# A change to a kernel

A Trainium2 kernel in Tile. Each change is traced through the code before it is run; then its result is given, and at the end why.

## The inputs

From the reference program:

~~~python
D_MODEL = 1024
BATCH = 1
SEQ = 1024
DEPTH = 2
DEC_BATCH = 1
DEC_SEQ = 32
PAST_LEN = 256
CHUNK = 64
N_A = DEPTH // 2
N_B = DEPTH - N_A
POOL_WINDOWS = (2, 4, 8, 16)
POOL_GROUP = D_MODEL // 8
POOL_WIDTH = 4 * POOL_GROUP
POOL_HIST = max(POOL_WINDOWS) - 1
N_DIFF_HEADS = 4
DIFF_HEAD_DIM = D_MODEL // 16
DIFF_V_DIM = 2 * DIFF_HEAD_DIM
DIFF_Q_WIDTH = N_DIFF_HEADS * 2 * DIFF_HEAD_DIM
DIFF_OUT_WIDTH = N_DIFF_HEADS * DIFF_V_DIM
N_MEM = 256
N_MEM_HEADS = 4
MEM_HEAD_DIM = D_MODEL // 8
MEM_WIDTH = N_MEM_HEADS * MEM_HEAD_DIM
MIX_IN = POOL_WIDTH + MEM_WIDTH
MIX_OUT = POOL_WIDTH + MEM_WIDTH
D_FF = 4 * D_MODEL
Q_BLOCK = 128
EPS = 1e-6
kernel_name = "yoco_pool_diffattn_streaming_step"
_drawn_inputs = setup_inputs
def setup_inputs(seed: int = 0) -> dict:
    key = jax.random.key(seed)
    ks = iter(jax.random.split(key, 32))
    f32 = jnp.float32
    nrm = lambda shape, s=1.0: jax.random.normal(next(ks), shape, f32) * s
    gain = lambda shape: 1.0 + 0.05 * jax.random.normal(next(ks), shape, f32)
    return {
        "x_prompt": nrm((BATCH, SEQ, D_MODEL)),
        "x_sample": nrm((DEC_BATCH, DEC_SEQ, D_MODEL)),
        "mem_prompt": nrm((BATCH, N_MEM, D_MODEL)),
        "cache_k": nrm((DEC_BATCH, PAST_LEN, N_DIFF_HEADS, DIFF_V_DIM)),
        "cache_v": nrm((DEC_BATCH, PAST_LEN, N_DIFF_HEADS, DIFF_V_DIM)),
        "cache_mem_k": nrm((DEPTH, DEC_BATCH, N_MEM, N_MEM_HEADS, MEM_HEAD_DIM)),
        "cache_mem_v": nrm((DEPTH, DEC_BATCH, N_MEM, N_MEM_HEADS, MEM_HEAD_DIM)),
        "state_pool": nrm((N_A, DEC_BATCH, POOL_HIST, POOL_WIDTH)),
        "g_attn": gain((DEPTH, D_MODEL)),
        "w_in": nrm((DEPTH, D_MODEL, MIX_IN), D_MODEL ** -0.5),
        "w_out": nrm((DEPTH, MIX_OUT, D_MODEL), MIX_OUT ** -0.5),
        "g_mem": gain((DEPTH, D_MODEL)),
        "w_mem_kv": nrm((DEPTH, D_MODEL, 2 * MEM_WIDTH), D_MODEL ** -0.5),
        "g_ffn": gain((DEPTH, D_MODEL)),
        "w_ff1": nrm((DEPTH, D_MODEL, D_FF), D_MODEL ** -0.5),
        "w_ff2": nrm((DEPTH, D_FF, D_MODEL), D_FF ** -0.5),
        "w_pool": nrm((N_A, 4, POOL_GROUP, POOL_GROUP), POOL_GROUP ** -0.5),
        "pool_scale": gain((N_A, POOL_WIDTH)),
        "lambda_qk": nrm((N_B, 4, DIFF_HEAD_DIM), 0.1),
        "g_subln": gain((N_B, DIFF_V_DIM)),
        "g_kv": gain((D_MODEL,)),
        "w_kv": nrm((D_MODEL, 2 * N_DIFF_HEADS * DIFF_V_DIM), D_MODEL ** -0.5),
        "g_final": gain((D_MODEL,)),
    }
def setup_inputs(seed=0):
    import zlib
    import numpy as np
    out = dict(_drawn_inputs(seed))
    spreads = {}
    factors = {'g_subln': 4.257}
    for name, (base, spread) in spreads.items():
        noise = np.random.default_rng([zlib.crc32(name.encode()), seed]).standard_normal(out[name].shape)
        drawn = base * np.exp(spread * noise) if base else spread * noise
        out[name] = __import__('jax').numpy.asarray(drawn.astype(out[name].dtype))
    for name, factor in factors.items():
        out[name] = (out[name] * factor).astype(out[name].dtype)
    return out
~~~

## The kernel

This version passes the check below. Parts that the changes do not touch are left out, as marked.

~~~python
import math
from contextlib import ExitStack
import numpy as np
import concourse.bass as bass
import concourse.tile as tile
from concourse import mybir
F32 = mybir.dt.float32
F32R = mybir.dt.float32r
AF = mybir.ActivationFunctionType
ALU = mybir.AluOpType
AX = mybir.AxisListType
D = 1024
SEQ = 1024
NS = 32
NT = SEQ + NS
GW = 352
NG = 3
C = 8
# ... lines 19 to 26 left out
NRAW = 6
# ... lines 28 to 34 left out
class Kern:
    def __init__(self, ctx, tc, t):
        self.ctx, self.tc, self.nc, self.t = ctx, tc, tc.nc, t
    def mm3(self, ps, ah, al, bh, bl, first, last, more=False):
        mm = self.nc.tensor.matmul
        mm(ps, lhsT=ah, rhs=bh, start=first, stop=False, skip_group_check=more)
        mm(ps, lhsT=ah, rhs=bl, start=False, stop=False, skip_group_check=more)
        self.last_mm = mm(ps, lhsT=al, rhs=bh, start=False, stop=last, skip_group_check=more)
    def split(self, hi, lo, src, lo_eng=None):
        self.nc.scalar.copy(hi, src)
        (lo_eng or self.nc.vector).tensor_tensor(lo, src, hi.bitcast(F32), ALU.subtract)
# ... lines 46 to 70 left out
    def raw_tile(self, src):
        raw = self.wpool.tile([128, 4, 128], F32, tag="wraw", name="wraw", bufs=NRAW)
        self.nc.sync.dma_start(raw.rearrange("p a b -> p (a b)"), src)
        return raw
    def weight_load(self):
# ... lines 76 to 78 left out
        if w is None:
            self.wstop = True
        else:
            self.wraw.append(([self.raw_tile(w[0][:, 512 * a:512 * a + 512]) for a in range(2)],) + w[1:])
    def part(self, src, eng):
# ... lines 84 to 86 left out
        self.nc.scalar.copy(hi, src)
        eng.tensor_tensor(lo, src, hi.bitcast(F32), ALU.subtract)
        return hi, lo
    def weight_split(self):
        nc = self.nc
        if not self.wraw:
            self.weight_load()
        if not self.wraw:
            return
        raws, gcol, eng = self.wraw.pop(0)
        if gcol is not None:
            for a, raw in enumerate(raws):
                g = self.gains[:, gcol + 4 * a:gcol + 4 * a + 4].unsqueeze(2).broadcast_to([128, 4, 128])
                nc.gpsimd.tensor_tensor(raw, raw, g, ALU.mult)
        self.wready.append([self.part(raw, eng) for raw in raws])
    def weight(self):
        while len(self.wready) < 1 + self.ahead:
            n = len(self.wready)
            self.weight_split()
            if len(self.wready) == n:
                break
        return self.wready.pop(0)
    def dense(self, ps, W, g, turn=False):
        steps = self.g_dense(ps, W, g)
        with self.tc.issue_after(self.last_mm.ins) if turn else ExitStack():
            next(steps)
        for _ in steps:
            pass
    def g_dense(self, ps, W, g, chunks=range(C)):
        for c in chunks:
            hi, lo = W[c // 4]
            self.mm3(ps, hi[:, c % 4, :], lo[:, c % 4, :], self.xh[g][:, c, :], self.xl[g][:, c, :],
                     c == 0, c == C - 1)
            yield 0.45
        if chunks[-1] == C - 1:
            self.tick()
    def stile(self):
# ... lines 124 to 132 stand in the diff
        return self.psum.tile([128, 512], F32, tag="dn", name="dn", bufs=2)
    def sctile(self):
        return self.psum.tile([128, 1024], F32, tag="sc", name="sc", bufs=2)
    def alloc_x(self, g):
        h = self.xpool.tile([128, C, GW], F32R, tag=f"xh{g}", name=f"xh{g}")
        l = self.xpool.tile([128, C, GW], F32R, tag=f"xl{g}", name=f"xl{g}")
        self.xh[g], self.xl[g] = h, l
    def after(self, tiles, fn):
        self.pend.append([tiles, fn])
    def tick(self):
        due = [x for x in self.pend if x[0] <= 1]
        self.pend = [[n - 1, fn] for n, fn in self.pend if n > 1]
        for _, fn in due:
            fn()
    def sumsq_add(self, acc, x, first, pool, N=GW, tag="sq", eng=None):
# ... lines 148 to 153 left out
        (eng or nc.vector).tensor_tensor(acc, acc, sq, ALU.add)
    def rstd(self, acc, n, r, pool=None, tile=None, out=False):
        nc = self.nc
        N = r.shape[-1]
        ps = (tile or self.stile)()[:, :N]
        acc = acc if isinstance(acc, list) else [acc]
        for i, part in enumerate(acc):
            nc.tensor.matmul(ps, lhsT=self.ones, rhs=part, start=i == 0, stop=i == len(acc) - 1)
        y = (pool or self.base).tile([128, N], F32, tag="rs_y", name="rs_y", bufs=1)
        nc.scalar.activation(y, ps, AF.Ln, bias=self.epsc, scale=1.0 / n)
        nc.scalar.activation(y, y, AF.Exp, scale=-0.5)
        nc.scalar.activation(r, y, AF.Square)
        nc.vector.scalar_tensor_tensor(r, ps, n * EPS, r, ALU.add, ALU.mult)
        nc.vector.tensor_scalar(r, r, -0.5 / n, 1.5, ALU.mult, ALU.add)
# ... lines 168 to 172 left out
    def take(self, x, g, c, gcol=None, pool=(1, 3, 5)):
        h, lo = self.xh[g][:, c, :], self.xl[g][:, c, :]
        if gcol is None:
            self.split(h, lo, x, self.nc.gpsimd if c in pool else self.nc.vector)
            return
        gain = self.gains[:, gcol + c:gcol + c + 1]
        self.nc.scalar.mul(h, x, gain)
        self.nc.vector.scalar_tensor_tensor(lo, x, gain, h.bitcast(F32), ALU.mult, ALU.subtract)
    def setup(self):
        nc, t, ctx, tc = self.nc, self.t, self.ctx, self.tc
        self.done = set()
        self.pu, self.pend, self.last_exp, self.last_add = {}, [], None, None
        self.wlist, self.wraw, self.wready, self.ahead, self.wstop = self.weights(), [], [], 1, False
        self.base = ctx.enter_context(tc.tile_pool(name="base", bufs=1))
        self.dram = ctx.enter_context(tc.tile_pool(name="dram", bufs=1, space=bass.MemoryType.DRAM))
        self.wpool = ctx.enter_context(tc.tile_pool(name="wpool", bufs=1))
        self.wdest = self.wpool, NW
        self.xpool = ctx.enter_context(tc.tile_pool(name="xpool", bufs=1))
        self.xh, self.xl, self.rs = [None] * NG, [None] * NG, [None] * NG
# ... lines 192 to 199 left out
        self.oscr = [[self.dram.tile([128, NT], F32, name=f"oscr{l}{c}") for c in range(8)] for l in range(2)]
        self.xscr = [self.dram.tile([128, C, GW], F32, name=f"xscr{g}") for g in range(NG)]
    def setup_late(self, b):
# ... lines 203 to 206 left out
        self.claim(b, (("os", 512, 2),))
        nc.sync.dma_start(self.dists, t["dists"])
        for i in range(0, 1152, 384):
            dt = b.tile([128, 384], F32, tag="os", name="dt", bufs=2)
# ... lines 211 to 214 left out
        lq = b.tile([128, 388], F32, tag="os", name="lq", bufs=2)
# ... lines 216 to 220 left out
        nc.vector.tensor_reduce(sm, pr, AX.X, ALU.add)
# ... lines 222 to 224 left out
        nc.vector.tensor_scalar(self.lam, ex[:, 0:1], ex[:, 1:2], LAM_INIT, ALU.subtract, ALU.add)
        self.gsub = b.tile([128, 1], F32, name="gsub")
        nc.vector.tensor_scalar(self.gsub, self.gains[:, GSUB:GSUB + 1], 1.0 - LAM_INIT, None, ALU.mult)
    def mem_load(self, p):
        self.mx = p.tile([128, C, 256], F32, name="memx", tag="memx")
        self.nc.sync.dma_start(self.mx, self.t["mem"])
    def mem_rstd(self, p):
        self.mr = p.tile([128, 256], F32, tag="mr", name="mr")
        acc = p.tile([128, 256], F32, tag="mks", name="macc", bufs=2)
        for c in range(C):
            self.sumsq_add(acc, self.mx[:, c, :], c == 0, p, 256, "mvs", self.nc.gpsimd)
        self.rstd(acc, D, self.mr)
    def mem_gain(self, l, p):
        for _ in self.mem_gains(l, p):
            pass
    def mem_gains(self, l, p):
        nc = self.nc
        self.mh = p.tile([128, C, 256], F32R, tag="mh", name="mh")
        self.ml = p.tile([128, C, 256], F32R, tag="ml", name="ml")
        for c in range(C):
# ... lines 245 to 253 left out
    def mem_kv(self, l, j, p):
        nc, t = self.nc, self.t
        W = self.weight()
        ps = self.dntile()[:, :256]
        for c in range(C):
            hi, lo = W[c // 4]
            self.mm3(ps, hi[:, c % 4, :], lo[:, c % 4, :], self.mh[:, c, :], self.ml[:, c, :], c == 0, c == C - 1)
# ... lines 261 to 269 left out
    def mem_v(self, l, j, s, p):
        nc, t = self.nc, self.t
        pt = self.dntile()[:, :256]
# ... lines 273 to 275 left out
        nc.scalar.copy(s2.rearrange("p a b -> p (a b)"), pt)
        nc.sync.dma_start(t["mem_v"][l, j - 4], s2)
        nc.sync.dma_start(self.vscr[l][j - 4], s2)
    def mem_project(self, l, h, p, out, qs, gate=()):
        nc = self.nc
        W = self.weight()
        for key in gate:
            yield from self.until(key)
        q = [self.qp.tile([128, 2, 512], F32R, tag="q", name="mq", bufs=self.nq) for a in range(2)]
        for g in range(NG):
            ps = self.dntile()[:, :GW]
            yield from self.g_dense(ps, W, g)
            qf = p.tile([128, GW], F32, tag="qf", name="qf", bufs=2)
            nc.vector.tensor_tensor(qf, ps, self.rs[g], ALU.mult)
            for a, lo, hi in ((0, 0, 512), (1, 512, SEQ)):
                lo, hi = max(lo, g * GW), min(hi, (g + 1) * GW)
                if lo < hi:
                    s = slice(lo - 512 * a, hi - 512 * a)
                    self.split(q[a][:, 0, s], q[a][:, 1, s], qf[:, lo - g * GW:hi - g * GW], nc.gpsimd)
            if g == NG - 1:
                nc.gpsimd.tensor_copy(qs[:, h, :], qf[:, GW - NS:])
        out[h] = q
    def mem_load_kv(self, l, h, p):
# ... lines 299 to 303 left out
        self.split(k[:, 0], k[:, 1], kr)
        vr = p.tile([128, 2, 128], F32, tag="mkr", name="mvr", bufs=1)
        nc.sync.dma_start(vr, self.vscr[l][h])
        self.split(v[:, 0], v[:, 1], vr)
        return k, v
    def mem_scores(self, p, kv, q, key):
        nc = self.nc
        k = kv[0]
        sc = self.sctile()
        for i in range(4):
            qc = slice(128 * i, 128 * i + 128)
# ... lines 315 to 322 left out
        self.done.add(key)
        yield 0.33
    def mem_values(self, l, h, half, p, kv, pr):
        nc = self.nc
        v = kv[1]
        parts = []
        for a in range(2):
            pt = self.mmtile()
            for i in range(4):
                b = 256 * i + 128 * a
                nc.tensor.transpose(pt[:, 128 * i:128 * i + 128], pr[:, b:b + 128], self.ident)
            ph = p.tile([128, 512], F32R, tag="aTh", name="aTh", bufs=2)
            pl = p.tile([128, 512], F32R, tag="aTl", name="aTl", bufs=2)
            self.split(ph, pl, pt)
            parts.append((ph, pl))
            yield 0.6
        po = self.mmtile()
# ... lines 340 to 348 stand in the diff
        vc = self.qp.tile([128, 4, 2, 128], F32, tag="q", name="mvc", bufs=self.nq)
        nc.scalar.dma_start(kc, t["cmk"][l])
# ... lines 351 to 356 stand in the diff
        nc.gpsimd.tensor_scalar(pr, pr, rs[:, 0:1], 1.0, ALU.mult, ALU.mult)
        yield from self.wait(4)
        pt = self.mmtile()[:, :256]
        for a in range(2):
            nc.tensor.transpose(pt[:, 128 * a:128 * a + 128], pr[:, 128 * a:128 * a + 128], self.ident)
        aT = p.tile([128, 256], F32, tag="aTh", name="msT", bufs=2)
        nc.scalar.copy(aT, pt)
        yield from self.wait(2)
        po = self.mmtile()[:, :128]
        for h in range(4):
            for a in range(2):
                b = 128 * a + NS * h
                nc.tensor.matmul(po[:, NS * h:NS * h + NS], lhsT=vc[:, h, a, :], rhs=aT[:, b:b + NS],
# ... lines 370 to 377 stand in the diff
            self.need(fill, qq, h)
            with self.tc.issue_after(self.last_exp.ins) if self.last_exp else ExitStack():
# ... lines 380 to 385 stand in the diff
                yield from self.mem_scores(p, kv, qq[h][half], ("m", l, h, half))
                self.later(3, self.mem_values(l, h, half, p, kv, self.mem_pr))
    def until(self, key):
        while key not in self.done:
            yield None
    def wait(self, w):
        while w > 0:
            yield 1.0
            w -= 1.0
    def drive(self, units, fill, ratio):
        self.queue, self.side, self.round = [], [], 0
        for unit in units:
            while self.step(unit, fill, ratio):
                pass
        idle = iter(())
        while self.queue or self.side:
            self.step(idle, fill, ratio)
    def step(self, unit, fill, ratio):
        w = next(unit, None)
        alive = w is not None
        owed = w or 0.0
        while self.queue and self.queue[0][0] <= self.round:
            t = next(self.queue[0][1], None)
            if t is None:
# ... lines 410 to 413 left out
        for x in list(self.side):
            t = next(x, None)
            if t is None:
# ... lines 417 to 421 left out
        while owed > 0:
            t = next(fill, -1.0)
            if t is None or t < 0:
# ... lines 425 to 427 left out
    def weave(self, main, other):
        for i, w in enumerate(main):
# ... lines 430 to 432 left out
        for _ in other:
            pass
# ... lines 435 to 437 left out
    def later(self, rounds, gen):
        self.queue.append((self.round + rounds, gen))
    def need(self, fill, where, k):
        while k not in where:
            t = next(fill, 0.0)
            assert t is not None or k in where
    def softmax(self, p, sc, P, n, W, scale, tag="pA3"):
        nc = self.nc
        st = p.tile([128, 16], F32, tag="st", name="st", bufs=4)
        pr = p.tile([128, n * W], F32, tag=tag, name="pr", bufs=2)
        nc.vector.tensor_reduce(st[:P, 0:n], sc[:P, :n * W].rearrange("p (a b) -> p a b", a=n), AX.X, ALU.max)
        nc.vector.tensor_scalar(st[:P, 4:4 + n], st[:P, 0:n], -scale, None, ALU.mult)
        for i in range(n):
            s = slice(W * i, W * i + W)
# ... lines 452 to 455 left out
    def pool_tile(self, g):
        nc, t = self.nc, self.t
        U = self.qp.tile([128, 30 + SEQ + NS], F32, tag="q", name="U", bufs=self.nq)
        nc.gpsimd.memset(U[:, 0:15], 0.0)
        if g > 1:
            nc.sync.dma_start(U[:, 15 + SEQ:30 + SEQ], t["hist"][g])
        return U
    def pool_dense(self, W, U, gg):
        ps = self.dntile()[:, :GW]
        yield from self.g_dense(ps, W, gg)
        self.pool_take(ps, U, gg)
    def pool_take(self, ps, U, gg):
        nc = self.nc
        n = min(GW, SEQ - gg * GW)
        nc.vector.tensor_tensor(U[:, 15 + gg * GW:15 + gg * GW + n], ps[:, :n], self.rs[gg][:, :n], ALU.mult)
        if n < GW:
            nc.vector.tensor_tensor(U[:, 30 + SEQ:], ps[:, n:GW], self.rs[gg][:, n:], ALU.mult)
    def pool_project(self, g, p):
        W = self.weight()
        U = self.pool_tile(g)
        for gg in range(NG):
            yield from self.pool_dense(W, U, gg)
        self.pu[g] = U
    def pool_diff(self, g, p, U, out):
        nc, t = self.nc, self.t
        w = 2 << g
        E = 30 + SEQ + NS
        nc.sync.dma_start(t["pool_p"][g], U[:, SEQ:SEQ + 15])
        nc.sync.dma_start(t["pool_s"][g], U[:, SEQ + 15 + NS:])
        yield
        src = U
        for k in range(g + 1):
            lo, sh = (2 << k) - 1, 1 << k
            dst = self.qp.tile([128, E], F32, tag="q", name="S", bufs=self.nq)
            nc.vector.tensor_tensor(dst[:, lo:], src[:, lo:], src[:, lo - sh:E - sh], ALU.add)
# ... lines 491 to 495 left out
        nc.vector.scalar_tensor_tensor(df[:, 15:15 + SEQ], src[:, 15:15 + SEQ], 1.0 / w, U[:, 15:15 + SEQ],
                                       ALU.mult, ALU.subtract)
        yield
        nc.vector.scalar_tensor_tensor(df[:, 30 + SEQ:], src[:, 30 + SEQ:], 1.0 / w, U[:, 30 + SEQ:],
                                       ALU.mult, ALU.subtract)
        nc.vector.tensor_tensor(df[:, 15:14 + w], e[:, :w - 1], U[:, 15:14 + w], ALU.subtract)
# ... lines 502 to 504 left out
        for lo, hi in ((0, 512), (512, SEQ)):
            self.split(dh[:, lo:hi], dl[:, lo:hi], df[:, 15 + lo:15 + hi])
            yield
        self.split(dh[:, SEQ:], dl[:, SEQ:], df[:, 30 + SEQ:])
    def pool_out(self, g, p, d):
# ... lines 510 to 512 left out
        for gg in range(NG):
            s = slice(gg * GW, (gg + 1) * GW)
            ps = self.mmtile()[:, :GW]
            self.mm3(ps, self.wph[:, g, :], self.wpl[:, g, :], dh[:, s], dl[:, s], True, True)
            o = p.tile([128, GW], F32, tag="os", name="po", bufs=2)
            nc.scalar.mul(o, ps, sc)
            nc.sync.dma_start(self.oscr[0][g][:, s], o)
            yield 0.45
    def mix0(self, U, mp):
        nc, t = self.nc, self.t
        with self.tc.tile_pool(name="att0", bufs=1, reuse_waits="tile") as p:
            qs = p.tile([128, 4, NS], F32, name="mqs")
            self.claim(p, (("qf", GW, 2), ("st", 16, 4), ("pA3", 1024, 2), ("aTh", 512, 2), ("aTl", 512, 2),
                           ("mkr", 256, 1), ("mk", 512, 1), ("mv", 512, 1), ("os", 512, 2)))
            self.icnt = p.tile([128, 16], F32, name="icnt")
            nc.sync.dma_start(self.icnt, t["icnt"])
            dd, qq = {}, {}
            wr = p.tile([128, 4, 128], F32, tag="pA3", name="wpr", bufs=2)
            self.wph = mp.tile([128, 4, 128], F32R, tag="wph", name="wph")
            self.wpl = mp.tile([128, 4, 128], F32R, tag="wpl", name="wpl")
            nc.sync.dma_start(wr, t["w_pool"])
            self.split(self.wph, self.wpl, wr)
            self.mem_load(mp)
            self.mix0_drive(p, mp, dd, qq, qs, U)
    def claim(self, p, tags):
        for tag, n, bufs in tags:
            p.tile([128, n], F32, tag=tag, name=tag, bufs=bufs)
    def mix0_drive(self, p, mp, dd, qq, qs, U):
        fill = self.fill0(p, mp, dd, qq, qs, U)
        self.drive([self.mem_unit(0, p, fill, qq, self.mem_sample(0, p, qs))], fill, 1.9)
        for w in fill:
            assert w is not None
    def fill0(self, p, mp, dd, qq, qs, U):
        def kv(*js):
            for j in js:
                yield from self.mem_kv(0, j, mp)
        yield from self.weave(self.pool_project(2, p), self.pool_diff(0, p, U[0], dd))
        yield from self.pool_out(0, p, dd[0])
        yield from self.weave(self.pool_project(3, p), self.mem_parts(mp))
        yield from self.weave(kv(0, 1, 2), self.pool_diff(1, p, U[1], dd))
        yield from self.pool_out(1, p, dd[1])
        yield from self.weave(kv(3, 4, 5), self.pool_diff(2, p, self.pu[2], dd))
        yield from self.pool_out(2, p, dd[2])
        yield from self.weave(kv(6, 7), self.pool_diff(3, p, self.pu[3], dd))
        yield from self.mem_project(0, 0, p, qq, qs)
        yield from self.pool_out(3, p, dd[3])
        yield from self.mem_project(0, 1, p, qq, qs)
        self.mem_gain(1, mp)
        for j in range(4):
# ... lines 562 to 570 stand in the diff
        kst = self.pd.tile([128, NT], F32, tag="kst", name="kst", bufs=1)
        for g in ORDER if h == 0 else range(NG):
            ps = self.dntile()[:, :GW]
            yield from self.g_dense(ps, W, g)
            nc.vector.tensor_tensor(kst[:, g * GW:(g + 1) * GW], ps, self.rs[g], ALU.mult)
        nc.sync.dma_start(t["kT"][h], kst)
        W = self.weight()
        if h:
            yield from self.until(("v", h - 1))
        vst = self.pd.tile([128, NT], F32, tag="vst", name="vst", bufs=1)
        for g in range(NG):
            ps = self.dntile()[:, :GW]
            yield from self.g_dense(ps, W, g)
            nc.vector.tensor_tensor(vst[:, g * GW:(g + 1) * GW], ps, self.rs[g], ALU.mult)
        nc.sync.dma_start(t["vT"][h], vst)
        W = self.weight()
        Q = []
        for g in range(NG):
            ps = self.dntile()[:, :GW]
            yield from self.g_dense(ps, W, g)
# ... lines 591 to 593 left out
            if h:
                yield from self.until(("s", h - 1, (end - 1) // 256))
            while lo < end:
                n = lo // 256
                hi = min(end, 256 * (n + 1))
                s = slice(lo - 256 * n, hi - 256 * n)
                if len(Q) == n:
                    Q.append(self.qp.tile([128, 2, 2, 256], F32R, tag="q", name="Q", bufs=self.nq))
                q = Q[n]
                for c in range(2):
                    b = slice(64 * c, 64 * c + 64)
                    self.split(q[b, c, 0, s], q[b, c, 1, s], qf[b, lo - g * GW:hi - g * GW], nc.gpsimd)
                lo = hi
                if hi == 256 * (n + 1):
                    qd = q.bitcast(F32)
                    for c in range(2):
                        b, o = slice(64 * c, 64 * c + 64), slice(64 - 64 * c, 128 - 64 * c)
                        nc.sync.dma_start(qd[o, c], qd[b, c])
            if g == NG - 1:
                nc.gpsimd.tensor_copy(smp["q"][:, h, :], qf[:, GW - NS:])
        out[h] = {"vst": vst, "kst": kst, "Q": Q}
    def diff_keys(self, h, d, p, smp):
# ... lines 616 to 619 left out
        for a in range(4):
            s = slice(256 * a, 256 * a + 256)
            nc.scalar.copy(KS[0:64, 0, s], kst[0:64, s])
            nc.scalar.copy(KS[64:128, 1, s], kst[64:128, s])
# ... lines 624 to 627 left out
    def diff_vals(self, h, d, p, smp):
# ... lines 629 to 632 left out
        for b in range(2):
            pt = self.mmtile()
# ... lines 635 to 637 left out
            self.split(V[:, 0, 4 * b:4 * b + 4, :].rearrange("p a b -> p (a b)"),
                       V[:, 1, 4 * b:4 * b + 4, :].rearrange("p a b -> p (a b)"), pt)
            yield 0.8
        pt = self.mmtile()
        nc.tensor.transpose(pt[:NS, :128], vst[:, SEQ:], self.ident)
        nc.scalar.copy(smp["v"][:, h, :], pt[:NS, :128])
        self.done.add(("v", h))
        yield 0.3
    def combine(self, p, P, W, p0, p1, r0, lr1):
        nc = self.nc
        nc.scalar.mul(p1[:P, :W], p1[:P, :W], lr1)
        nc.vector.scalar_tensor_tensor(p0[:P, :W], p0[:P, :W], r0, p1[:P, :W], ALU.mult, ALU.subtract)
    def diff_scores(self, h, pair, p, d, A):
# ... lines 651 to 654 left out
        for i in (2 * pair, 2 * pair + 1):
            qc = slice((i % 2) * 128, (i % 2) * 128 + 128)
# ... lines 657 to 659 left out
            for c in range(2):
                tile = self.sctile()
# ... lines 662 to 670 left out
                nc.vector.tensor_reduce(st[:, c:c + 1], sc, AX.X, ALU.max)
# ... lines 672 to 678 left out
                prs.append(pr)
# ... lines 680 to 686 left out
            A.append(prs[0])
            if i % 2:
                self.done.add(("s", h, pair))
            yield 0.33 * (pair + 1)
    def diff_values(self, h, pair, p, d, A):
# ... lines 692 to 694 left out
        po = None
        for kk in range(0, nk + 2, 2):
            if kk:
                if po is None:
                    po = self.mmtile()[:, :256]
                for a in range(2):
                    k = kk - 2 + a
                    self.mm3(po, V[:, 0, k, :], V[:, 1, k, :], ah[:, 256 * a:256 * a + 256],
                             al[:, 256 * a:256 * a + 256], k == 0, k == nk - 1)
            if kk < nk:
                pt = self.mmtile()
# ... lines 706 to 712 left out
                self.split(ah, al, pt)
                yield 0.9
        of = p.tile([128, 256], F32, tag="of", name="of", bufs=2)
        nc.scalar.copy(of, po)
        s = slice(256 * pair, 256 * pair + 256)
        self.side.append(self.subln(p, of, 256, lambda o: nc.sync.dma_start(self.oscr[1][h][:, s], o)))
        yield 0.6
    def subln(self, p, of, n, store):
# ... lines 721 to 725 left out
        self.rstd(sq, 128, r, p, self.mmtile)
# ... lines 727 to 729 left out
    def diff_sample(self, p, smp):
        nc, t = self.nc, self.t
        sc = self.sctile()
# ... lines 733 to 737 left out
        for h in range(4):
            for c in range(2):
                b = slice(64 * c, 64 * c + 64)
                o = sc[NS * h:NS * h + NS, 512 * c:512 * c + 288]
# ... lines 742 to 745 left out
        nc.vector.tensor_tensor(sb.rearrange("p (a b) -> p a b", a=2),
                                sc.rearrange("p (a b) -> p a b", a=2)[:, :, :288],
                                self.dists.unsqueeze(1).broadcast_to([128, 2, 288]), ALU.add)
# ... lines 749 to 752 left out
        pt = self.mmtile()
        for a in range(2):
            nc.tensor.transpose(pt[:, 128 * a:128 * a + 128], pr[:, 128 * a:128 * a + 128], self.ident)
        nc.tensor.transpose(pt[:NS, 256:384], pr[:, 256:288], self.ident)
        aT = p.tile([128, 384], F32, tag="aTh", name="dsT", bufs=2)
        nc.scalar.copy(aT[:, :256], pt[:, :256])
        nc.scalar.copy(aT[:NS, 256:], pt[:NS, 256:384])
        yield from self.wait(2)
        po = self.mmtile()[:, :128]
        for h in range(4):
            o = po[:, NS * h:NS * h + NS]
            for a in range(2):
                b = 128 * a + NS * h
                nc.tensor.matmul(o, lhsT=vc[:, h, a, :], rhs=aT[:, b:b + NS], start=a == 0, stop=False)
            nc.tensor.matmul(o, lhsT=smp["v"][:, h, :], rhs=aT[:NS, 256 + NS * h:256 + NS * h + NS],
                             start=False, stop=True)
        of = p.tile([128, 128], F32, tag="of", name="ofs", bufs=2)
        nc.scalar.copy(of, po)
        yield 0.6
        def store(o):
            for h in range(4):
                nc.sync.dma_start(self.oscr[1][h][:, SEQ:], o[:, NS * h:NS * h + NS])
        yield from self.subln(p, of, 128, store)
    def diff_unit(self, p, fill, dd, smp):
        for h in range(4):
            self.need(fill, dd, h)
# ... lines 779 to 788 left out
        self.side.append(self.diff_sample(p, smp))
    def mix1(self):
        self.nq, self.nmk = 4, 1
        with self.tc.tile_pool(name="attd", bufs=1, reuse_waits="tile") as self.pd, \
                self.tc.tile_pool(name="att1", bufs=1, reuse_waits="tile") as p:
            dd, qq = {}, {}
            self.qp = p
            self.claim(self.pd, (("kst", NT, 1), ("vst", NT, 1), ("ks", 2 * SEQ, 1), ("v", 2 * SEQ, 1), ("pA2", 768, 2),
                                 ("std", 8, 4), ("pad", 672, 1)))
            self.claim(p, (("q", 1024, self.nq), ("qf", GW, 2), ("st", 16, 4), ("pA3", 1024, 2), ("aTh", 512, 2),
                           ("aTl", 512, 2), ("mkr", 256, 1), ("mk", 512, 1), ("pad", 128, 1)))
            self.setup_late(p)
            self.claim(p, (("mv", 512, 1), ("p1", 1024, 1), ("rs_y", 256, 1), ("rs_r", 256, 1), ("sq", 256, 1),
                           ("of", 256, 2)))
            smp = {"q": p.tile([128, 4, NS], F32, name="qsd"), "k": p.tile([128, 4, NS], F32, name="ksd"),
                   "v": p.tile([NS, 4, 128], F32, name="vsd")}
# ... lines 805 to 830 stand in the diff
            for g in range(NG):
                nc.sync.dma_start(x[g][:, 0:3], xin[g][:, 0:3])
            for g in range(NG):
                nc.sync.dma_start(x[g][:, 3:8], xin[g][:, 3:8])
            with self.tc.tile_pool(name=f"out{l}", bufs=1, reuse_waits="tile") as po:
                self.claim(po, (("whi", 512, 2), ("wlo", 512, 2), ("xf", 4 * GW, 4)))
                self.project(l, sp, p, po, x, acc)
            with self.tc.tile_pool(name=f"h2{l}", bufs=1, reuse_waits="tile") as ph:
                self.claim(ph, (("ws", 512, 3),) + tuple((k, GW, 1) for k in ("b11", "b12", "b21", "b22", "g1")))
                self.ff(l, sp, p, ph, x, acc)
    def sum_tile(self, p, g):
        pool = p if g < 2 else self.xpool
# ... lines 843 to 851 stand in the diff
        def added(g, j, ps):
# ... lines 853 to 866 stand in the diff
            W[j] = self.weight()
        for g in range(2):
            for j in range(3, 8):
                ps = self.bank()
                self.dense(ps, W[j], g, True)
                added(g, j, ps)
            if g == 0:
                self.after(1, lambda: self.operands0(l, sp, po, x[0], acc[0]))
        more = self.operands1(l, sp, p, po, x[1], acc[1])
        for n, j in enumerate((3, 4, 5, 6, 7, 0, 1, 2)):
            ps = self.bank()
            self.dense(ps, W[j], 2, True)
            added(2, j, ps)
            if n < 3:
                self.wdest = self.wpool, NW
                W[n] = self.weight()
            if n:
                next(more, None)
        for _ in more:
            pass
# ... lines 887 to 892 left out
    def operand(self, name, pool, tag):
        self.X[name] = pool.tile([128, 2, 4, GW], F32R, tag=tag, name=name)
    def put(self, name, s, src, pool=False):
        self.split(self.X[name][:, 0, s, :], self.X[name][:, 1, s, :], src[:, s, :], self.nc.gpsimd if pool else None)
    def normed(self, l, g, x, half, po):
        out = po.tile([128, 4, GW], F32, tag="xf", name="xf", bufs=4)
        for c in range(0, 4, 2):
            for i in (c, c + 1):
                self.norm(l, g, x, 4 * half + i, out[:, i, :])
            yield out, slice(c, c + 2)
    def operands0(self, l, sp, po, x, acc):
        self.rs[0] = self.rstd(acc, D, self.new_rs(0), out=True)
        self.X, self.x0 = {}, []
        for half, name in enumerate(("B11", "B21")):
            self.operand(name, sp, f"s{half}")
            for out, s in self.normed(l, 0, x, half, po):
                self.put(name, s, out)
            self.x0.append(out)
    def operands1(self, l, sp, p, po, x, acc):
        def sub(out, a, b):
            for s in (slice(0, 2), slice(2, 4)):
# ... lines 914 to 917 left out
        self.operand("B22", sp, "s2")
        for name, tag in (("T1", "xh0"), ("T2", "xl0"), ("T3", "xh1"), ("T4", "xl1")):
            self.operand(name, self.xpool, tag)
        for b22, s in self.normed(l, 1, x, 1, po):
            self.put("B22", s, b22)
        yield
        for b12, s in self.normed(l, 1, x, 0, po):
            pass
# ... lines 926 to 930 left out
    def operands2(self, l, ph, x, acc):
        self.rs[2] = self.rstd(acc, D, self.new_rs(2), out=True)
        yield
        self.alloc_x(2)
        for c in range(C):
            xg = self.norm(l, 2, x, c, ph.tile([128, GW], F32, tag="h2h", name="xf", bufs=5))
            self.split(self.xh[2][:, c, :], self.xl[2][:, c, :], xg, self.nc.gpsimd if c % 2 else None)
            yield
    def ff(self, l, sp, p, ph, x, acc):
        self.l, self.p, self.ph = l, p, ph
        self.at, self.jobs = 0, []
        self.wdest = self.wpool, NW
# ... lines 943 to 951 left out
        self.plan_last(sp)
        self.jobs.sort(key=lambda x: x[0])
        while self.jobs[0][0] < 0:
            self.jobs.pop(0)[1]()
        self.D = [self.dntile()[:, :GW] for _ in range(2)]
        third = self.operands2(l, ph, x[2], acc[2])
        for _ in self.ff1_first():
# ... lines 959 to 962 left out
        for b in range(1, NB):
            for _ in self.ff1(b):
# ... lines 965 to 967 left out
        for _ in second:
            pass
# ... lines 970 to 976 left out
    def job(self, at, fn):
        self.jobs.append((at, fn))
# ... lines 979 to 986 left out
    def plan_weights(self, kind, b, at, loads, sums, parts):
# ... lines 988 to 991 left out
        def add(k):
            S[k] = S[2] if k == 4 else self.ph.tile([128, 4, 128], F32, tag="ws", name="ws", bufs=3)
            x, y, op = ((2, 3, ALU.add), (1, 0, ALU.subtract), (0, 2, ALU.subtract), (1, 2, ALU.subtract))[k - 1]
            x = S[1] if k == 2 else raw(x)
            y = S[2] if k == 4 else raw(y)
            nc.vector.tensor_tensor(S[k], x, y, op)
# ... lines 998 to 1000 left out
        if kind == "a" and b == 0:
            for k in range(4):
                self.job(-20, lambda k=k: self.block(kind, b, k))
            for k in ("A11", "A12", 1, 2, "S1", "S2", 3, 4, "S4", "S3", "A22", "A21"):
                self.job(-10, lambda k=k: add(k) if isinstance(k, int) else part(k))
            return
        for k, o in enumerate(loads):
# ... lines 1008 to 1015 left out
        pool, tag, bufs = {"p1": (self.xpool, "rs0", 1), "u2": (self.xpool, "rs1", 1), "G2": (self.xpool, "rs2", 1),
                           "T4": (self.xpool, "acc2", 1), "u3": (self.p, "acc0", 1), "T1": (self.p, "acc1", 1),
                           "T2": (self.p, "sq", 2), "T3": (self.p, "sq", 2),
                           "G1": (self.ph, "g1", 1) if b % 2 else (self.base, "rs_y", 1)}.get(
            k, (self.ph, k.lower(), 1))
# ... lines 1021 to 1026 left out
    def steps(self, ps, b, a, x, first=True, last=True, more=False):
# ... lines 1028 to 1036 left out
        yield from self.steps(ps, b, a, x, first=False, more=True)
# ... lines 1038 to 1041 left out
    def copy(self, k, ps):
        out = self.role(k)
        self.nc.scalar.copy(out, ps)
        return out
# ... lines 1046 to 1111 left out
    def ff2_pair(self, b, x):
        nc = self.nc
        H = self.H[b]
        X = [self.xtile()[:, :GW] for _ in range(4)]
        def add(g, j, u, ps):
            xj = x[g][:, j + 4 * u, :]
            nc.vector.tensor_tensor(xj, xj, ps, ALU.add)
        def product(ps, a, k, j, first=True, last=True, more=False):
# ... lines 1120 to 1144 left out
        for n, j in ((1, 0), (0, 0), (1, 1), (0, 1), (2, 0), (0, 2), (2, 1), (1, 2), (0, 3), (1, 3), (2, 2), (2, 3)):
# ... lines 1146 to 1154 left out
            add(1, j, 2 - n, Y[j])
# ... lines 1156 to 1159 left out
    def plan_last(self, sp):
        place = []
        def late(k):
            n = len(place) % 4
            t = sp.tile([128, 4, 2, GW], F32R, tag=f"s{len(place) // 4}", name="h2") if n == 0 else place[-1]
            place.append(t)
# ... lines 1166 to 1180 left out
    def ff2_last(self, l, p, x):
        nc = self.nc
        acc = [self.sum_tile(p, g) for g in range(NG)]
        rows = [(b, i) for b in range(NWB, NB) for i in range(2)]
        for g in ORDER:
            if l == 0:
                self.alloc_x(g)
            for j in range(8):
                ps = (self.dntile if j % 2 else self.mmtile)()[:, :GW]
                for n, (b, i) in enumerate(rows):
# ... lines 1191 to 1195 left out
                nc.vector.tensor_tensor(xj, xj, ps, ALU.add)
# ... lines 1197 to 1202 left out
                if l == 0:
                    self.take(xj, g, j, pool=())
# ... lines 1205 to 1216 left out
    def finish(self, l, g, p, x, acc):
# ... lines 1218 to 1220 left out
        if l:
            for c in range(C):
# ... lines 1223 to 1229 left out
    def x_sums(self, g, xg, p):
        acc = p.tile([128, GW], F32, tag="acc", name=f"acc{g}", bufs=3)
        for c in range(C):
            self.sumsq_add(acc, xg[:, c, :], c == 0, p)
        return acc
    def warm(self, p, n):
        w = p.tile([128, 512], F32R, name="warm")
        self.nc.vector.memset(w.bitcast(F32), 1.0)
        ps = self.sctile()[:, 512:]
        for _ in range(n):
            self.nc.tensor.matmul(ps, lhsT=w[:, :128], rhs=w, start=True, stop=True)
    def start(self, U):
        nc, t, tc = self.nc, self.t, self.tc
        with tc.tile_pool(name="pre", bufs=1, reuse_waits="tile") as pre:
            x = [pre.tile([128, C, GW], F32, name=f"x{g}") for g in reversed(range(NG))][::-1]
            W = [[], []]
            raws = []
            src = next(self.wlist)[0]
            for a in range(2):
                raw = self.wpool.tile([128, 4, 128], F32, tag="wraw", name="wraw", bufs=NRAW)
                nc.scalar.dma_start(raw.rearrange("p a b -> p (a b)"), src[:, 512 * a:512 * a + 512])
                raws.append(raw)
# ... lines 1252 to 1259 left out
            for g in range(2):
                nc.sync.dma_start(U[g][:, 15 + SEQ:30 + SEQ], t["hist"][g])
# ... lines 1262 to 1264 left out
            self.alloc_x(0)
            for a in range(2):
                W[0].append(self.part(raws[a], nc.vector))
                for c in range(4 * a, 4 * a + 4):
                    self.take(x[0][:, c, :], 0, c, GA)
            self.weight_split()
            W[1] = self.wready.pop(0)
            banks = [[self.dntile(), self.mmtile()] for _ in range(2)]
            sc = self.sctile()
            banks.append([sc[:, :512], sc[:, 512:]])
            acc = []
            for g in range(NG):
                if g:
                    self.alloc_x(g)
                    for c in range(C):
                        self.take(x[g][:, c, :], g, c, GA)
                for k in range(2):
                    for _ in self.g_dense(banks[g][k][:, :GW], W[k], g):
                        pass
                    if g == NG - 1:
                        self.factors(acc, k, banks, U)
                acc.append(self.x_sums(g, x[g], pre))
            self.factors(acc, 2, banks, U)
    def factors(self, acc, g, banks, U):
        with self.tc.issue_after(self.last_mm.ins):
            self.rstd(acc[g], D, self.new_rs(g))
        for k in range(2):
            self.pool_take(banks[g][k], U[k], g)
# ... lines 1293 to 1312 stand in the diff
    y = np.arange(1152)[None, :] - YOFF
    dtab = -np.abs(pidx - y).astype(np.float32)
    vis = (y // 64) <= (pidx // 64)
    dtab = np.where(vis, dtab, np.float32(-2.0 ** 100)).astype(np.float32)
    dists = -np.abs(PAST + np.arange(NS)[:, None] - np.arange(PAST + NS)[None, :]).astype(np.float32)
    dists = np.concatenate([dists * np.float32(8.0 * s) for s in SLOPES])
    icnt = np.broadcast_to((1.0 / np.arange(1, 17, dtype=np.float32)).astype(np.float32), (128, 16))
    return {"ident": ident, "dtab": dtab, "dists": dists, "icnt": np.ascontiguousarray(icnt)}
def _pack_in(w):
    d, n = w.shape
    return w.reshape(d // 128, 128, n // 128, 128).transpose(2, 1, 0, 3).reshape(n // 128, 128, d)
def _tokens(xp, xs):
    x = np.concatenate([xp[0], xs[0]], axis=0)
    return x.reshape(NG, GW, C, 128).transpose(0, 3, 2, 1)
def _cols(*vs):
    return np.concatenate([np.asarray(v).reshape(-1, 128).T for v in vs], axis=1)
def kernel(**inputs):
# ... lines 1330 to 1334 left out
    arr["mem"] = a["mem_prompt"][0].reshape(256, C, 128).transpose(2, 1, 0)
# ... lines 1336 to 1349 left out
    outs = {"y": (NG, 128, C, GW), "mem_k": (2, 4, 128, 256), "mem_v": (2, 4, 128, 2, 128),
# ... lines 1351 to 1373 left out
~~~

## The check

Each version is built for the chip and then run in the instruction-level simulator with its race detector on. The run must end, and the outputs must be finite and agree with the reference within bounds. A version can fail by a data race, a semaphore race, a deadlock, NaN or inf, wrong values, a read of memory that it has not written, or a refusal by the build. The simulator fills memory that was never written with NaN and refuses most reads of bytes that still belong to an earlier tile. Tile gives a tile its slot at its first write; tiles of one tag take their slots in the order in which the code first writes them, while other ready work may be reordered; a deadlock over slots is found when the kernel is built.

## Change 1, to the kernel above

~~~diff
--- before.py
+++ after.py
@@ -124,9 +124,13 @@
         return self.xtile() if self.xbanks else self.sctile()[:, :512]
     def xtile(self):
         return self.psum.tile([128, 512], F32, tag="xb", name="xb", bufs=4)
-    def banks(self, name, xbanks):
+    def banks(self, xbanks):
+        if self.psum_pool:
+            self.psum_pool.__exit__(None, None, None)
+        self.n_pools += 1
         self.xbanks = xbanks
-        return self.tc.tile_pool(name=name, bufs=1, space=bass.MemoryType.PSUM, reuse_waits="tile")
+        self.psum_pool = self.tc.tile_pool(name=f"ps{self.n_pools}", bufs=1, space=bass.MemoryType.PSUM, reuse_waits="tile")
+        self.psum = self.psum_pool.__enter__()
     def mmtile(self):
         return self.psum.tile([128, 512], F32, tag="mm", name="mm", bufs=2)
     def dntile(self):
@@ -340,9 +344,17 @@
         for a in range(2):
             self.mm3(po, v[:, 0, a], v[:, 1, a], parts[a][0], parts[a][1], a == 0, a == 1)
             yield 0.65
-        o = p.tile([128, 512], F32, tag="os", name="mo", bufs=2)
-        nc.scalar.copy(o, po)
-        nc.sync.dma_start(self.oscr[l][4 + h][:, 512 * half:512 * half + 512], o)
+        if h < 3:
+            o = p.tile([128, 512], F32, tag="os", name="mo", bufs=2)
+            nc.scalar.copy(o, po)
+            nc.sync.dma_start(self.oscr[l][4 + h][:, 512 * half:512 * half + 512], o)
+            self.done.add(("o", l, h, half))
+            return
+        for g in range(NG):
+            a, b = max(512 * half, g * GW), min(512 * half + 512, (g + 1) * GW)
+            if a < b:
+                s = slice(a - g * GW, b - g * GW)
+                self.split(self.xh[g][:, C - 1, s], self.xl[g][:, C - 1, s], po[:, a - 512 * half:b - 512 * half])
     def mem_sample(self, l, p, qs):
         nc, t = self.nc, self.t
         kc = self.qp.tile([128, 4, 256], F32, tag="q", name="mkc", bufs=self.nq)
@@ -351,6 +363,7 @@
         nc.scalar.dma_start(vc, t["cmv"][l])
         yield from self.wait(3)
         sc = self.stile()
+        self.done.add(("m", l, "s"))
         for h in range(4):
             nc.tensor.matmul(sc[NS * h:NS * h + NS, :256], lhsT=qs[:, h, :], rhs=kc[:, h, :], start=True, stop=True)
         pr, rs = self.softmax(p, sc, 128, 1, 256, SC_MEM)
@@ -370,8 +383,11 @@
                                  start=a == 0, stop=a == 1)
         o = p.tile([128, 4, NS], F32, tag="os", name="oss", bufs=2)
         nc.scalar.copy(o.rearrange("p a b -> p (a b)"), po)
-        for h in range(4):
+        for h in range(3):
             nc.sync.dma_start(self.oscr[l][4 + h][:, SEQ:], o[:, h, :])
+        s = slice(GW - NS, GW)
+        self.split(self.xh[2][:, C - 1, s], self.xl[2][:, C - 1, s], o[:, 3, :])
+        self.done.add(("o", l, "s"))
         yield 0.6
     def mem_unit(self, l, p, fill, qq, sample):
         for h in range(4):
@@ -380,6 +396,7 @@
                 kv = self.mem_load_kv(l, h, p)
             self.last_exp = None
             if h == 3:
+                self.need(fill, self.done, ("x", l))
                 self.side.append(sample)
             for half in range(2):
                 yield from self.backlog(2)
@@ -562,9 +579,11 @@
             yield from self.mem_kv(1, j, mp)
         yield from self.mem_project(0, 2, p, qq, qs)
         yield from self.mem_project(0, 3, p, qq, qs, [("m", 0, 0, 1)])
+        self.new_x(0)
         for j in range(4, 8):
             yield from self.mem_kv(1, j, mp)
         self.tick()
+        yield from self.open_tiles(0)
     def diff_project(self, h, p, out, smp):
         nc, t = self.nc, self.t
         W = self.weight()
@@ -805,26 +824,49 @@
             qs = p.tile([128, 4, NS], F32, name="mqs")
             fill = self.fill1(p, dd, qq, smp, qs)
             self.drive([self.diff_unit(p, fill, dd, smp), self.mem_unit(1, p, fill, qq, self.mem_sample(1, p, qs))], fill, 0.8)
+            for w in fill:
+                assert w is not None
     def fill1(self, p, dd, qq, smp, qs):
         for h in range(4):
             yield from self.diff_project(h, p, dd, smp)
         gates = [[("s", 3, 1)], [("s", 3, 3)], [("m", 1, 0, 1)], [("m", 1, 1, 1)]]
         for h in range(4):
             yield from self.mem_project(1, h, p, qq, qs, gates[h])
+        self.new_x(1)
+        yield from self.open_tiles(1)
+    def new_x(self, l):
+        for g in range(NG):
+            self.alloc_x(g)
+        self.done.add(("x", l))
+    def open_tiles(self, l):
+        W = self.W = {}
+        self.open = []
+        for c in range(C - 1):
+            if c > 3:
+                for key in (("o", l, c - 4, 0), ("o", l, c - 4, 1), ("o", l, "s")):
+                    yield from self.until(key)
+            self.head(l, c)
+            if c < 3:
+                W[c] = self.weight()
+        places = [(0, 0), (0, 1), (0, 2), (1, 0), (1, 1), (1, 2)]
+        for n, (g, j) in enumerate(places):
+            if n == 2:
+                yield from self.until(("m", l, 3, 1))
+                X = [t[:, 512 * i:512 * i + 512] for t in (self.sctile(), self.sctile()) for i in range(2)]
+            ps = (self.dntile() if n < 2 else X[n - 2])[:, :GW]
+            self.open.append((g, j, ps))
+            yield from self.g_dense(ps, W[j], g, range(C - 1))
+    def head(self, l, c):
+        for g in range(NG):
+            o = self.wpool.tile([128, 512], F32, tag="wraw", name="o", bufs=NRAW)[:, :GW]
+            self.nc.sync.dma_start(o, self.oscr[l][c][:, g * GW:(g + 1) * GW])
+            self.take(o, g, c)
     def tail(self, l):
         nc, t = self.nc, self.t
         xin = t["xT"] if l == 0 else self.xscr
         with self.tc.tile_pool(name=f"s{l}", bufs=1, reuse_waits="tile") as sp, \
                 self.tc.tile_pool(name=f"ff{l}", bufs=1, reuse_waits="tile") as p:
-            o = [sp.tile([128, C, GW], F32, tag=f"s{g}", name=f"o{g}") for g in range(NG)]
-            for cs in (range(7), range(7, 8)):
-                for g in range(NG):
-                    for c in cs:
-                        nc.sync.dma_start(o[g][:, c, :], self.oscr[l][c][:, g * GW:(g + 1) * GW])
-            for g in range(NG):
-                self.alloc_x(g)
-                for c in range(C):
-                    self.take(o[g][:, c, :], g, c)
+            self.claim(sp, tuple((f"s{g}", C * GW, 1) for g in range(NG)))
             x = [p.tile([128, C, GW], F32, name=f"x{g}") for g in range(NG)]
             acc = [self.sum_tile(p, g) for g in range(NG)]
             self.claim(p, (("sq", GW, 2),))
@@ -843,9 +885,7 @@
         return pool.tile([128, GW], F32, tag=f"acc{g}", name=f"acc{g}")
     def bank(self):
         self.turn += 1
-        if self.turn < 8:
-            return (self.xtile if self.turn < 4 else self.dntile if self.turn < 6 else self.mmtile)()[:, :GW]
-        return (self.dntile, self.dntile, self.mmtile, self.mmtile)[self.turn % 4]()[:, :GW]
+        return (self.mmtile, self.mmtile, self.dntile, self.dntile)[self.turn % 4]()[:, :GW]
     def project(self, l, sp, p, po, x, acc):
         nc = self.nc
         self.turn = -1
@@ -853,14 +893,12 @@
             nc.vector.tensor_tensor(x[g][:, j, :], x[g][:, j, :], ps, ALU.add)
             self.sumsq_add(acc[g], x[g][:, j, :], j == first[g], p, eng=nc.gpsimd if g < 1 else None)
         first = (0, 0, 3)
-        W = {j: self.weight() for j in range(3)}
-        open_ = [(g, j, self.bank()) for g in range(2) for j in range(3)]
-        for cs in (range(7), range(7, 8)):
-            for g, j, ps in open_:
-                for _ in self.g_dense(ps, W[j], g, cs):
-                    pass
-                if cs[-1] == 7:
-                    added(g, j, ps)
+        W = self.W
+        for g, j, ps in self.open:
+            for _ in self.g_dense(ps, W[j], g, range(C - 1, C)):
+                pass
+            added(g, j, ps)
+        self.banks(True)
         self.ahead = 0
         for j in range(3, 8):
             self.wdest = (po, 2) if j == 7 else (self.wpool, NW)
@@ -1293,20 +1331,20 @@
     def run(self):
         self.setup()
         self.nq, self.nmk = 6, 1
+        self.psum_pool, self.n_pools = None, 0
+        self.banks(False)
         with self.tc.tile_pool(name="mem", bufs=1, reuse_waits="tile") as mp:
             self.claim(mp, (("wph", 512, 1), ("wpl", 512, 1), ("memx", 2048, 1), ("mh", 2048, 1), ("ml", 2048, 1),
                             ("mr", 256, 1), ("mks", 256, 2), ("mvs", 256, 2)))
             with self.tc.tile_pool(name="mq0", bufs=1, reuse_waits="tile") as self.qp:
                 U = [self.pool_tile(g) for g in range(2)]
-                with self.banks("ps0", False) as self.psum:
-                    self.start(U)
-                    self.mix0(U, mp)
-        with self.banks("ps1", True) as self.psum:
-            self.tail(0)
-        with self.banks("ps2", False) as self.psum:
-            self.mix1()
-        with self.banks("ps3", True) as self.psum:
-            self.tail(1)
+                self.start(U)
+                self.mix0(U, mp)
+        self.tail(0)
+        self.banks(False)
+        self.mix1()
+        self.tail(1)
+        self.psum_pool.__exit__(None, None, None)
 def _tables():
     ident = np.eye(128, dtype=np.float32)
     pidx = np.arange(128)[:, None]
~~~

### Trace

1. The diff, hunk by hunk.
- `banks` closes the current PSUM pool and opens a new one (`ps1`, `ps2`, ...).
- `mem_values` stores to `oscr` only for h < 3. For h = 3 it splits PSUM straight into chunk 7 of `xh`/`xl`.
- `mem_sample` adds two keys, stores three heads, and splits the fourth into `xh[2]`/`xl[2]`, columns 320:352.
- `mem_unit` needs `("x", l)` before the sample starts.
- `fill0` and `fill1` call `new_x` and `open_tiles`; `mix1` drains the fill.
- `head` loads `oscr` into tag `wraw`. `tail` loses its `o` tiles and claims `s0..s2`.
- `bank`, `project` and `run` change tile order, finish six open tiles, and move the pool switches.

2. PSUM count. A False pool holds dn 2 + mm 2 + sc 2x2 banks = 8. A True pool holds xb 4 + dn 2 + mm 2 = 8. `open_tiles` keeps (0,0) and (0,1) in the two dn tiles and the other four in halves of two `sc` tiles: each [128,512] F32 half is 2048 bytes, one bank. The Trainium skill's page on PSUM says a starting matmul clears the written bits of its whole bank; each open tile has its own bank, so no group clears another. Chunk 0 starts, chunk 7 comes with `range(C - 1, C)` and stops. Six places, six tiles, same order in `self.open`.

3. Can a later user need a held slot? dn: after `open_tiles` starts its tiles in `fill0`, `mem_kv(1, 4..7)` and `self.tick()` have already run. In `fill1` all `dntile` calls precede. sc: X is taken after `until(("m", l, 3, 1))`, the last scores. The sample's `stile()` precedes `("o", l, "s")`, which chunk 4 already awaited. `subln` uses `mmtile`. mm is not held. So nothing between there and `project` needs sc or dn, and this slot cycle closes.

4. Code-level gates. `need(fill, self.done, ("x", l))` asserts progress. At h = 3, the `next` that sets `out[3]` runs straight on into `new_x`: in `fill1` it then runs heads 0 to 3 and stops at `until(("o", 1, 0, 0))`, yielding None with the key already present if needed. In `fill0` likewise the key is set at once, then `mem_kv` runs. The sample is appended after that key, so `self.xh[2]` is the new tile. `("o", l, 0..2, half)` come from queued `mem_values`, which `drive` finishes; after it, the drain finds all keys set and no None. No circular generator wait.

5. Does `new_x` replace a tile that later code reads? After it in `fill0` only `mem_kv` runs, on `mh`/`ml`; in `fill1` nothing projects. Old `xh` readers are earlier in code, so the one slot per tag waits for them.

6. Columns of chunk 7. Half 0: g=0 takes `po` 0:352 to 0:352; g=1 takes 352:512 to 0:160. Half 1: g=1 takes 512:704, `po` 0:192, to 160:352; g=2 takes 704:1024, `po` 192:512, to 0:320. The sample writes 320:352. All 352 columns of each g are covered. The chunk is 4 + 3 = 7, as `oscr[l][7]` was. ScalarE and VectorE read PSUM here, with one PSUM operand for the subtract (`hi` is in SBUF), which is legal. Reads of chunk 7 come in `project`, after the drained `drive`. `oscr[l][7]` is neither written nor read now.

7. Heads 0 to 6 read `oscr`. For l = 0, c < 4 come from `pool_out`, all earlier in the same generator. For c = 4..6 the keys `("o", l, c-4, 0)`, `(.., 1)` and `("o", l, "s")` are set after the store calls. Together those stores cover 0:512, 512:1024 and SEQ:.

8. For l = 1, c < 4: who writes before the read? `diff_values` via `subln` on the side, and `diff_sample`'s store. No key guards these. The fill reaches `head(1, 0)` only past the gate `("m", 1, 1, 1)` plus a full `mem_project` of 24 chunk yields. `diff_sample` joins the side when `diff_unit` ends, and each side entry advances every round. Four memory halves lie before the gate, each preceded by `backlog(2)` against `mem_values`, which has four yields apiece; further rounds follow during the 10.8 units of projection unless `need` at h = 3 pulls them in bulk, and then six halves lie behind. Queued diff values come ahead of memory values in the queue. The waits of `diff_sample` and `subln` are partly in omitted lines, as is `backlog`. The printed counts give roughly 20 rounds against a dozen or so; this favours the writes coming first but no printed line proves it.

9. Tag `wraw`. `o` is [128,512] F32, 2048 bytes per partition, equal to [128,4,128], so no growth. Each `o` is freed by its `take`. Held weights are W[0..2] plus one ahead, the same four sets `project` held before, in the same list order (`mem_kv` first). Could a fourth set waiting for a weight slot pin raws? It pins two of six; four still rotate for heads 3 to 6. No cycle shows. The value of NW is left out.

10. `tail`. `claim(sp, ...)` reserves C*GW per tag, the size of the later [128,2,4,GW] operands, and reads nothing. `xin` loads are unchanged. `take` on gpsimd for chunks 1, 3, 5 uses SBUF only.

11. Pool switching. `banks(True)` runs after all six `added`, so the old tiles have had their last use in code, and `reuse_waits="tile"` makes new tiles wait on old ones. `bank()` begins at turn 0 with mm, mm, dn, dn, both tags present in the new pool. `stile` follows `xbanks`, set at the same time; no `rstd` falls between. The exit happens with SBUF pools `sp`, `p`, `po` opened later still open; those are in another memory, and PSUM pools alone nest properly. How the builder treats that is not printed. `run` sets `psum_pool` to None before the first call, and the last pool is closed at the end.

12. Weighing. The riskiest new access is the ungated `head(1, 0..3)` read of `oscr[1]`, closed in all likelihood by the `("m", 1, 1, 1)` gate and the rounds behind it; a failure there would be a read of unwritten DRAM. Next are the out-of-order pool exit and slot pressure. Chunk 7 coverage and the bank ownership are closed by counts. The forecast is a pass.

Verdict before the run: it passes the check (chance of passing: 74 in 100).

### Result

The version passed the check.

## Why change 1 passed

A near version read memory that it had not written, or went out of bounds:

~~~text
RuntimeError: Attempt to read data for sbuf tensor acc1_15775 (id: 2288) accessed memory that's potentially conflicting with
  - mvr_15485 (line 309, 
~~~

From that version to this one:

~~~diff
--- before.py
+++ after.py
@@ -825,4 +825,6 @@
             fill = self.fill1(p, dd, qq, smp, qs)
             self.drive([self.diff_unit(p, fill, dd, smp), self.mem_unit(1, p, fill, qq, self.mem_sample(1, p, qs))], fill, 0.8)
+            for w in fill:
+                assert w is not None
     def fill1(self, p, dd, qq, smp, qs):
         for h in range(4):
~~~

It holds because the new loop in `mix1`, `for w in fill: assert w is not None`, runs `open_tiles(1)` to its end. The code decides this: `drive` pulls `fill` only while `owed > 0`. Once both units are done it steps with `idle`, whose `w` is None, so `owed` starts at 0.0; what the queued and side generators may add to it stands in left-out lines. The drive ends when both lists are empty, whether or not `fill` is.

`open_tiles` may take its third place only after `until(("m", l, 3, 1))`. That key is set in the last `mem_scores`, which then yields only 0.33. After it `drive` has only that round and the queued and side work left to pull with, while places (0, 2), (1, 0), (1, 1) and (1, 2) are still to be opened, each with seven yields of 0.45. `mix0_drive` already had such a loop; `mix1` did not need one before tiles were opened at the end of `fill1`.

Without the loop, `self.open` is cut short. In `project`, `first = (0, 0, 3)`, so `acc[1]` gets its first write only from `added(1, 0, ps)`, and (1, 0) is the fourth place. The loop over j = 3 to 7 then adds into an unwritten `acc1`. The near version's message names a read of `acc1_15775` over bytes of `mvr_15485`, a tile of the closed `att1` pool. The missing (1, 0) entry is the likely path; where the generator stopped is not printed. The `x` additions of the missing places are lost by the same cut, and so are any chunks before 7 that the last opened tile had not yet run; chunk 7 itself is run by `project` for every entry in `self.open`.

The trace in hindsight. The forecast was right, but its central risk was another one: step 12 ranks the ungated `head(1, 0..3)` read first. The drain appears only in steps 1 and 4, as "the drain finds all keys set and no None"; what is lost without it was never asked.

Step 4 says the generator "stops at until(("o", 1, 0, 0))". The printed code makes the stop certain only at `("o", l, "s")`, since the sample is appended after the need. Whether the earlier key is still missing depends on `backlog`, whose body is left out.

Step 8's "roughly 20 rounds against a dozen or so" rests on left-out lines. The pass settles steps 8 and 11 for the simulator's run and the build; the chip is not run.

To carry over. When work that later code depends on moves to the end of a generator pulled on demand, check that something exhausts the generator before its results are used, above all where its last gate opens only with the driver's last unit.
